# A change to a kernel

A Trainium2 kernel in Tile. Each change is traced through the code before it is run; then its result is given, and at the end why.

## The inputs

From the reference program:

~~~python
D_MODEL = 1024
BATCH = 1
SEQ = 2048
DEPTH = 1
GRID_W = 64
CTX_LEN = 256
HG_DIM = 128
HG_WIDTH = D_MODEL // 2
HG_HEADS = HG_WIDTH // HG_DIM
MLP_WIDTH = D_MODEL - HG_WIDTH
MLP_HEADS = 4
MLP_DIM = MLP_WIDTH // MLP_HEADS
MLP_CHUNK = 128
SCAN_CHUNK = 32
MIX_WIDTH = HG_WIDTH + MLP_WIDTH
PROJ_WIDTH = 5 * HG_WIDTH + 2 * MLP_WIDTH
D_FF = 2816
CONV_W = 3
EPS = 1e-6
kernel_name = "hybrid_hgrn2_gmlp_dit_prefix"
_drawn_inputs = setup_inputs
def setup_inputs(seed: int = 0) -> dict:
    key = jax.random.key(seed)
    ks = jax.random.split(key, 22)
    nrm = jax.random.normal
    L, D, F = DEPTH, D_MODEL, D_FF
    return {
        "x": nrm(ks[0], (BATCH, SEQ, D), jnp.float32),
        "c": nrm(ks[1], (BATCH, D), jnp.float32),
        "ctx": nrm(ks[2], (BATCH, CTX_LEN, D), jnp.float32),
        "c_ctx": nrm(ks[3], (D,), jnp.float32),
        "w_ada": nrm(ks[4], (L, D, 6 * D), jnp.float32) * (0.5 * D ** -0.5),
        "b_ada": nrm(ks[5], (L, 6 * D), jnp.float32) * 0.02,
        "norm_mix": 1.0 + 0.1 * nrm(ks[6], (L, D), jnp.float32),
        "norm_ffn": 1.0 + 0.1 * nrm(ks[7], (L, D), jnp.float32),
        "w_in": nrm(ks[8], (L, D, PROJ_WIDTH), jnp.float32) * D ** -0.5,
        "lb_logits_fwd": nrm(ks[9], (L, HG_WIDTH), jnp.float32),
        "lb_logits_bwd": nrm(ks[10], (L, HG_WIDTH), jnp.float32),
        "hg_norm": 1.0 + 0.1 * nrm(ks[11], (L, HG_WIDTH), jnp.float32),
        "sgu_norm_g": 1.0 + 0.1 * nrm(ks[12], (L, MLP_WIDTH), jnp.float32),
        "sgu_norm_b": 0.02 * nrm(ks[13], (L, MLP_WIDTH), jnp.float32),
        "w_spatial": nrm(ks[14], (L, MLP_HEADS, MLP_CHUNK, MLP_CHUNK), jnp.float32) * MLP_CHUNK ** -0.5,
        "b_spatial": 1.0 + 0.1 * nrm(ks[15], (L, MLP_HEADS, MLP_CHUNK), jnp.float32),
        "w_out": nrm(ks[16], (L, MIX_WIDTH, D), jnp.float32) * MIX_WIDTH ** -0.5,
        "w_up": nrm(ks[17], (L, D, 2 * F), jnp.float32) * D ** -0.5,
        "conv_w": nrm(ks[18], (L, CONV_W, CONV_W, F), jnp.float32) / CONV_W,
        "conv_b": 0.02 * nrm(ks[19], (L, F), jnp.float32),
        "w_down": nrm(ks[20], (L, F, D), jnp.float32) * F ** -0.5,
        "norm_final": 1.0 + 0.1 * nrm(ks[21], (D,), jnp.float32),
    }
def setup_inputs(seed=0):
    import zlib
    import numpy as np
    out = dict(_drawn_inputs(seed))
    spreads = {}
    factors = {'ctx': 200.0,
     'c_ctx': 123.725,
     'hg_norm': 3.737,
     'sgu_norm_g': 3.804,
     'sgu_norm_b': 25.181,
     'b_spatial': 3.641,
     'conv_b': 8.0}
    for name, (base, spread) in spreads.items():
        noise = np.random.default_rng([zlib.crc32(name.encode()), seed]).standard_normal(out[name].shape)
        drawn = base * np.exp(spread * noise) if base else spread * noise
        out[name] = __import__('jax').numpy.asarray(drawn.astype(out[name].dtype))
    for name, factor in factors.items():
        out[name] = (out[name] * factor).astype(out[name].dtype)
    return out
~~~

## The kernel

This version passes the check below. Parts that the changes do not touch are left out, as marked.

~~~python
from contextlib import ExitStack
import numpy as np
import concourse.bass as bass
from concourse import mybir
from concourse.masks import make_identity
from concourse._compat import with_exitstack
F32 = mybir.dt.float32
F32R = mybir.dt.float32r
BF16 = mybir.dt.bfloat16
U8 = mybir.dt.uint8
AF = mybir.ActivationFunctionType
ALU = mybir.AluOpType
PSUM = bass.MemoryType.PSUM
DRAM = bass.MemoryType.DRAM
P = 128
D = 1024
NK = D // P
SEQ = 2048
TH = SEQ // 2
NCH = TH // P
CTX = 256
HW = 512
NH = 4
FF = 2816
NF = FF // P
GW = 64
RH = TH // GW
EPS = 1e-6
LV = [1, 2, 4, 8, 16, 32, 64]
AL = 512
def level_masks():
    i = np.arange(P)
    m = []
    for b in LV:
        same = (i[:, None] // (2 * b)) == (i[None, :] // (2 * b))
        opp = (i[:, None] // b) != (i[None, :] // b)
        m.append(same & opp)
    m.append(np.eye(P, dtype=bool))
    return np.ascontiguousarray(np.stack(m, 1).reshape(P, 8 * P).astype(np.float32))
def view(t, off, dims):
    return bass.AP(t.tensor, t.offset + off, [list(t.ap[0])] + [list(d) for d in dims])
class Tensor:
    def __init__(self, engine):
        self.engine, self.t = engine, 0.0
    def matmul(self, out, lhsT, rhs, **kw):
        n = 1
        for _, count in rhs.ap[1:]:
            n *= count
        self.t += n / 2400 + 0.0135 if rhs.dtype == F32R else 2 * max(0.112, n / 1200 + 0.005)
        return self.engine.matmul(out, lhsT, rhs, **kw)
    def transpose(self, out, in_, identity):
        self.t += 0.109
        return self.engine.transpose(out, in_, identity)
@with_exitstack
def tile_trunk(ctx, tc, x, c, cx, c_ctx, w_ada, b_ada, norm_mix, norm_ffn, w_in, hg_norm, sgu_g, sgu_b,
               w_sp, b_sp, w_out, w_up, conv_w, conv_b, w_down, norm_final, masks, out):
    nc = tc.nc
    V, S, G, T = nc.vector, nc.scalar, nc.gpsimd, Tensor(nc.tensor)
    ld = nc.sync.dma_start
    st = nc.sync.dma_start
    x = x[0]
    w_ada, w_in, w_out, w_up, w_down = w_ada[0], w_in[0], w_out[0], w_up[0], w_down[0]
    cst = ctx.enter_context(tc.tile_pool(name="cst", bufs=1))
    dr = ctx.enter_context(tc.tile_pool(name="dr", bufs=1, space=DRAM))
    ident = cst.tile([P, P], F32, name="ident")
    make_identity(nc, ident)
    ones = cst.tile([P, P], F32, name="ones")
    G.memset(ones, 1.0)
    vec = cst.tile([P, 50], F32, name="vec")
    taps = cst.tile([P, 9 * NF], F32, name="taps")
    mhalf = cst.tile([P, 8], F32, name="mhalf")
    G.memset(mhalf, -0.5)
    nmix, nffn, hgn, sgg, sgb, cvb = (vec[:, 0:8], vec[:, 8:16], vec[:, 16:20], vec[:, 20:24], vec[:, 24:28], vec[:, 28:50])
    a1 = cst.tile([P, 2, 8], F32, name="a1")
    s1 = cst.tile([P, 2, 8], F32, name="s1")
    a2 = cst.tile([P, 8], F32, name="a2")
    s2 = cst.tile([P, 8], F32, name="s2")
    cs2 = cst.tile([P, 8, 2], F32, name="cs2")
    g_d = dr.tile([2, D], F32, name="g_d")
    oT_d = [dr.tile([P, NK, TH], F32, name=f"oT{hh}") for hh in range(2)]
    xh_d = dr.tile([P, NK, TH], F32, name="xh_d")
    xl_d = dr.tile([P, NK, TH], F32, name="xl_d")
    wo_d = dr.tile([P, NK, 2, D], F32, name="wo_d")
    xn_d = [dr.tile([P, D], F32, name=f"xn{i}") for i in range(2 * NCH)]
    def rstd(pool, ss, n, scale, bias=EPS):
        r = pool.tile([P, 8], F32, tag="rs", name="rs")
        G.tensor_scalar(out=r[:, :n], in0=ss, scalar1=scale, scalar2=bias, op0=ALU.mult, op1=ALU.add)
        r2 = pool.tile([P, 8], F32, tag="rs2", name="rs2")
        G.tensor_tensor(out=r2[:, :n], in0=r[:, :n], in1=mhalf[:, :n], op=ALU.pow)
        return r2
    def split(hi, lo, raw, eng=None):
        S.copy(hi, raw)
        (eng or G).tensor_sub(lo, raw, hi.bitcast(F32))
    def mm3(ps, lhi, llo, rhi, rlo, first, last):
        T.matmul(ps, lhi, rhi, start=first, stop=False)
        T.matmul(ps, lhi, rlo, start=False, stop=False)
        T.matmul(ps, llo, rhi, start=False, stop=last)
    class Pump:
        def __init__(self):
            self.tasks, self.soon, self.at = [], [], 0.0
        def add(self, g):
            self.tasks.append(g)
        def later(self, fn, wait):
            self.soon.append((T.t + wait, fn))
        def step(self):
            while self.tasks:
                try:
                    wait = next(self.tasks[0])
                except StopIteration:
                    self.tasks.pop(0)
                    continue
                self.at = T.t + wait
                return
        def slot(self):
            due = [fn for at, fn in self.soon if at <= T.t]
            self.soon = [e for e in self.soon if e[0] > T.t]
            for fn in due:
                fn()
            if self.tasks and T.t >= self.at:
                self.step()
        def drain(self):
            while self.tasks:
                self.step()
        def flush(self):
            while self.soon:
                todo, self.soon = self.soon, []
                for _, fn in todo:
                    fn()
    hg_q, bg_q = Pump(), Pump()
    def slot():
        hg_q.slot()
        bg_q.slot()
    es1, esh, esw = ExitStack(), ExitStack(), ExitStack()
    with es1:
        ps = es1.enter_context(tc.tile_pool(name="ps1", bufs=1, space=PSUM, reuse_waits="tile"))
        p1 = es1.enter_context(tc.tile_pool(name="p1", bufs=1, reuse_waits="tile"))
        pm = es1.enter_context(tc.tile_pool(name="pm", bufs=1, reuse_waits="tile"))
        ph = esh.enter_context(tc.tile_pool(name="ph", bufs=1, side="right", reuse_waits="tile"))
        xh = p1.tile([P, NK, TH], F32R, name="xh", align_bytes=AL)
        xl = p1.tile([P, NK, TH], F32R, name="xl", align_bytes=AL)
        wsT = pm.tile([P, NH, P], F32, name="wsT")
        rh = pm.tile([P, NH, P], F32, name="rh")
        msk = pm.tile([P, 8, P], U8, name="msk")
        hf = [pm.tile([P, P], F32, name=f"hf{h}") for h in range(NH)]
        hb = [pm.tile([P, P], F32, name=f"hb{h}") for h in range(NH)]
        tb0 = [pm.tile([P, NCH], F32, name=f"tb0_{h}") for h in range(NH)]
        def bank(tag):
            return ps.tile([P, 512], F32, tag=tag, name=tag, bufs={"pj": 3, "sc": 2, "mi": 3}[tag])
        def raw_tile():
            return p1.tile([P, D], F32, tag="raw", name="raw", bufs=3)
        w_n = [0]
        def load_w_in(col):
            raw = raw_tile().rearrange("p (k c) -> p k c", c=P)
            ld(raw, w_in[:, col:col + P].rearrange("(k p) c -> p k c", p=P))
            hi = p1.tile([P, NK, P], F32R, tag="whi", name="whi", bufs=2, align_bytes=AL)
            lo = p1.tile([P, NK, P], F32R, tag="wlo", name="wlo", bufs=2, align_bytes=AL)
            w_n[0] += 1
            split(hi, lo, raw, V if w_n[0] < 12 and w_n[0] % 2 else G)
            return hi, lo
        def x_norm(xs, tiles, n):
            ss = pm.tile([P, 8], F32, tag="xss", name="xss", bufs=2)
            for i in range(n):
                jk = pm.tile([P, D], BF16, tag="xjk", name="xjk")
                ld(xs[i], tiles[i])
                S.activation(jk, xs[i], AF.Square, accum_out=ss[:, i:i + 1])
            r = rstd(pm, ss[:, :n], n, 1.0 / D)
            for i in range(n):
                V.tensor_scalar(out=xs[i], in0=xs[i], scalar1=r[:, i:i + 1], scalar2=None, op0=ALU.mult)
        def x_mod(pt, which, k, hi, lo, n, eng):
            fl = pm.tile([P, 512], F32, tag="sig", name="xfl", bufs=2)
            V.tensor_scalar(out=fl[:, :n], in0=pt, scalar1=a1[:, which, k:k + 1], scalar2=s1[:, which, k:k + 1],
                            op0=ALU.mult, op1=ALU.add)
            split(hi, lo, fl[:, :n], eng)
        def rows_of(src, t0, n):
            return [src[(t0 + i) * P:(t0 + i + 1) * P, :] for i in range(n)]
        cc = pm.tile([P, 8, 2], F32, name="cc")
        ld(cc[:, :, 0], c[0].rearrange("(p k) -> p k", k=8))
        ld(cc[:, :, 1], c_ctx.rearrange("(p k) -> p k", k=8))
        sg = pm.tile([P, 8, 2], F32, name="sg")
# ... lines 180 to 184 left out
        def ctx_rows():
            x_norm(xc, rows_of(cx[0], 0, 2), 2)
            for k in range(NK):
                for i in range(2):
                    o = (k % 2) * 256 + i * P
                    T.transpose(pct[k // 2][:, o:o + P], xc[i][:, k * P:(k + 1) * P], ident)
        xg = [ph.tile([P, D], F32, tag=t, name="xg", bufs=2) for t in ("vt", "vt", "sgt", "sgt")]
        for e in range(8):
            wt = ph.tile([P, 8, 256], F32, tag="K" if e % 3 else "Q", name="wt", bufs=2 if e % 3 else 1, align_bytes=AL)
            ld(wt, wv[:, :, e * 256:(e + 1) * 256])
            if e == 0:
                rows = ph.tile([2, 2 * D], F32, tag="F", name="rows", align_bytes=AL)
                ld(rows, b_ada[0:1, :2 * D].broadcast_to([2, 2 * D]))
            if e == 3:
                vr = pm.tile([50, P], F32, tag="gu", name="vr", bufs=2)
# ... lines 200 to 221 left out
        chl = ph.tile([P, NK, CTX], F32R, tag="F", name="ch", align_bytes=AL)
        cll = ph.tile([P, NK, CTX], F32R, tag="Q", name="cl", align_bytes=AL)
# ... lines 224 to 226 left out
        def x_first(g0, xs):
            for k in range(NK):
                pt = bank("mi")
                for i in range(4):
                    T.transpose(pt[:, i * P:(i + 1) * P], xs[i][:, k * P:(k + 1) * P], ident)
                sl = slice(g0 * P, g0 * P + 512)
                x_mod(pt, 0, k, xh[:, k, sl], xl[:, k, sl], 512, V if k % 2 else G)
                if k % 2:
                    yield 1.6
        done = set()
        def x_start():
            xk = [ph.tile([P, 2, D], F32, tag="K", name="xk", bufs=2, align_bytes=AL) for i in range(2)]
            xs = [xk[i // 2][:, i % 2, :] for i in range(4)]
            yield from x_first(0, xg)
            done.add("x0a")
            x_norm(xs, rows_of(x, 4, 4), 4)
            yield 2.0
            yield from x_first(4, xs)
        def x_second():
            xk = ph.tile([P, 2, D], F32, tag="K", name="xk2", bufs=2, align_bytes=AL)
            sp = ph.tile([P, 4, 512], F32R, tag="K", name="sp", bufs=2, align_bytes=AL)
# ... lines 248 to 265 left out
        def misc():
            for l in range(0, 8, 4):
                mf = pm.tile([P, 4, P], F32, tag="gu", name="mf", bufs=2)
# ... lines 269 to 271 left out
            wsr = pm.tile([P, NH, P], F32, tag="nt", name="wsr", bufs=2)
            ld(wsr, w_sp[0].rearrange("h p q -> p h q"))
            bsb = pm.tile([P, NH, P], F32, tag="nt", name="bsb", bufs=2)
# ... lines 275 to 289 left out
            for i in range(2):
                tr = pm.tile([99, P], F32, tag="nt", name="tr", bufs=2)
# ... lines 292 to 296 left out
        def level_update(arr, W, B, tot, kk):
            n = W // (2 * B)
            nb = W // B
            o = view(arr, 0, [[2 * B, n], [W + B, 2], [1, B]])
            if kk:
                t = view(tot, nb + 1, [[2, n], [-(nb + 1), 2], [0, B]])
            else:
                t = view(tot, 1, [[2, n], [nb - 1, 2], [0, B]])
            V.tensor_mul(o, o, t)
        def next_tot(tot, W, B):
            nb = W // B
            od = B in (1, 4, 16, 64)
            t2 = ph.tile([P, 2 * (W // (2 if od else 4))], F32, tag=f"T{int(od)}", name="tot")
            t2 = t2[:, :nb].rearrange("p (d n) -> p d n", d=2)
            V.tensor_mul(t2, tot[:, :, 0::2], tot[:, :, 1::2])
            return t2
        def run_banks(banks, peek=None):
            keys = [(b[0], b[2]) for b in banks]
            cols = list(dict.fromkeys(keys))
# ... lines 316 to 318 left out
            for i, (col, n0, n, sink, pre) in enumerate(banks):
# ... lines 320 to 336 left out
                if keys[i] not in keys[i + 1:]:
                    nxt.pop(keys[i])
        def tile_banks(col, sink, W=TH, pre=None):
            return [(col, n0, min(512, W), sink, pre if n0 == 0 else None) for n0 in range(0, W, 512)]
        def sink_gate(F, K, d_t, d_k):
            def f(n0, n, pj):
                S.activation(F[:, d_t, n0:n0 + n], pj, AF.Sigmoid)
                S.activation(K[:, d_k, n0:n0 + n], pj, AF.Sigmoid, scale=-1.0)
            return f
        def sink_gate_x(F, K, d_t, d_k):
            def f(n0, n, pj):
                S.activation(F[:, d_t, n0:n0 + n], pj, AF.Sigmoid)
                if d_k == 0:
                    o = view(K, n0, [[2, n // 2], [TH + 1, 2]])
                else:
                    o = view(K, n0 + TH, [[2, n // 2], [1 - TH, 2]])
                S.activation(o, pj.rearrange("p (m h) -> p m h", h=2), AF.Sigmoid, scale=-1.0)
            return f
        def level_keys(K, B, tot):
            W, nb = TH, TH // B
            K2 = ph.tile([P, 2, W], F32, tag="K", name="K2", bufs=2, align_bytes=AL)
# ... lines 358 to 374 left out
        def sink_v(vt):
            def f(n0, n, pj):
                vc = pm.tile([P, 512], F32, tag="vv", name="vv", bufs=2)
                S.copy(vc[:, :n], pj)
                def g():
                    pt = bank("mi")
                    for i in range(n // P):
                        T.transpose(pt[:, i * P:(i + 1) * P], vc[:, i * P:(i + 1) * P], ident)
                    S.copy(vt[:, n0:n0 + n], pt[:, :n])
                hg_q.later(g, 2.2)
            return f
        def ctx_state(h, F, K, vt):
# ... lines 387 to 396 left out
            kt = ph.tile([P, 512], F32, tag="on", name="ckt", bufs=2)
# ... lines 398 to 404 left out
            for d, dst in ((0, hf[h]), (1, hb[h])):
                a, b = (0, 1) if d == 0 else (1, 0)
                t = ph.tile([P, P], F32, tag="cdh", name="cdh", bufs=2)
# ... lines 408 to 411 left out
        def need(q, what):
            while what not in done:
                assert q.tasks
                q.step()
        def marked(g, what):
            yield from g
            done.add(what)
        cS = ph.tile([P, 4, CTX], F32, tag="S", name="cS")
        cf = ph.tile([P, NCH + 1, P], F32, tag="fs", name="cf")
        cb = ph.tile([P, NCH + 1, P], F32, tag="bst", name="cb")
# ... lines 422 to 429 left out
            def pre(h=h):
                if h >= 2:
                    need(hg_q, ("ctx", h - 2))
                if h:
                    F, K, vt = sets[(h - 1) % 2]
                    hg_q.add(marked(ctx_state(h - 1, F, K, vt), ("ctx", h - 1)))
# ... lines 436 to 439 left out
        def ctx_last():
            hg_q.add(marked(ctx_state(NH - 1, *sets[1]), ("ctx", NH - 1)))
        qb_d = [dr.tile([P, TH], F32, name=f"qb{h}") for h in range(NH)]
        op_d = [dr.tile([P, TH], F32, name=f"op{h}") for h in range(NH)]
        dh_d = [dr.tile([P, TH], F32, name=f"dh{h}") for h in range(NH)]
        sg_d = [dr.tile([P, TH], F32, name=f"sg{h}") for h in range(NH)]
        def sgu(hh, h):
            z = {}
            def su(n0, n, pj):
                gu = pm.tile([P, 512], F32, tag="gu", name="gu", bufs=2)
                S.activation(gu, pj, AF.Gelu)
                while n0 not in z:
                    hg_q.flush()
                zt = z.pop(n0)
                G.tensor_mul(zt, zt, gu)
                st(oT_d[hh][:, 4 + h, n0:n0 + n], zt)
            def sv(n0, n, pj):
                gv = pm.tile([P, 512], F32, tag="vv", name="gv", bufs=2)
                S.activation(gv, pj, AF.Gelu)
                def ln():
# ... lines 460 to 462 left out
                    bs = pm.tile([P, 4, 6], F32, tag="bs", name="bs", bufs=2)
                    mv = pm.tile([P, 4, 2], F32, tag="mv", name="mv", bufs=2)
# ... lines 465 to 468 left out
                    nt = pm.tile([P, 512], F32, tag="nt", name="nt", bufs=2)
# ... lines 470 to 472 left out
                    def mix():
                        pz = bank("mi")
                        for i in range(4):
                            T.matmul(pz[:, i * P:(i + 1) * P], nt[:, i * P:(i + 1) * P], wsT[:, h, :],
                                     start=True, stop=True)
                        V.scalar_tensor_tensor(out=nt.rearrange("p (c q) -> p c q", q=P),
                                               in0=pz.rearrange("p (c q) -> p c q", q=P), scalar=sgg[:, h:h + 1],
                                               in1=view(rh, h * P, [[0, 4], [1, P]]), op0=ALU.mult, op1=ALU.add)
                        z[n0] = nt
# ... lines 482 to 484 left out
        def o_norm(o):
            ss = ph.tile([P, 4], F32, tag="oss", name="oss", bufs=2)
            for i in range(4):
                jk = ph.tile([P, P], BF16, tag="ojk", name="ojk", bufs=2)
                S.activation(jk, o[:, i * P:(i + 1) * P], AF.Square, accum_out=ss[:, i:i + 1])
            r = rstd(ph, ss, 4, 1.0 / P)
            on = ph.tile([P, 512], F32, tag="on", name="on", bufs=2)
            V.tensor_mul(on.rearrange("p (c q) -> p c q", q=P), o.rearrange("p (c q) -> p c q", q=P),
                         view(r, 0, [[1, 4], [0, P]]))
            return on
        def o_gate(hh, h, g0, on, sg):
            pt = bank("mi")
            for i in range(4):
                T.transpose(pt[:, i * P:(i + 1) * P], on[:, i * P:(i + 1) * P], ident)
            ot = pm.tile([P, 512], F32, tag="ot", name="ot", bufs=2)
            V.scalar_tensor_tensor(out=ot, in0=pt, scalar=hgn[:, h:h + 1], in1=sg[:, g0:g0 + 512],
                                   op0=ALU.mult, op1=ALU.mult)
            st(oT_d[hh][:, h, g0:g0 + 512], ot)
# ... lines 503 to 515 left out
        def hg(hh, h, F, K, qs, vt, sgt):
            kd = ph.tile([P, TH], F32, tag="T1", name="kd")
            G.tensor_add(kd, K[:, 0, :], K[:, 1, :])
            Q = ph.tile([P, 2, TH], F32, tag="Q", name="Q", align_bytes=AL)
# ... lines 520 to 522 left out
            sc = ph.tile([P, NCH, P], F32, tag="S", name="sc")
# ... lines 524 to 532 left out
            for l, B in enumerate(LV):
# ... lines 534 to 546 left out
                K = level_keys(K, B, tot)
                tot = next_tot(tot, TH, B)
                yield 4.2
            kt = ph.tile([P, 2, TH], F32, tag="K", name="kt", bufs=2, align_bytes=AL)
# ... lines 551 to 559 left out
            fs = ph.tile([P, NCH + 1, P], F32, tag="fs", name="fs")
            bs_ = ph.tile([P, NCH + 1, P], F32, tag="bst", name="bs_")
# ... lines 562 to 579 left out
            for g in range(0, NCH, 4):
# ... lines 581 to 591 left out
                else:
                    ot = pm.tile([P, 512], F32, tag="ot", name="op", bufs=2)
# ... lines 594 to 601 left out
        def deferred(h):
            t = ph.tile([P, 2, TH], F32, tag="Q", name="Qb", align_bytes=AL)
            Qb, sgt = t[:, 0, :], t[:, 1, :]
            op = ph.tile([P, TH], F32, tag="S", name="op")
            bs_ = ph.tile([P, NCH + 1, P], F32, tag="bst", name="bs2")
# ... lines 607 to 627 left out
        def ada_block(e):
            col = 2 * D + e * 512
            acc = pm.tile([P, 512], F32, tag="acc", name="acc")
# ... lines 631 to 642 left out
            if e in (0, 1, 6, 7):
                T.matmul(pa[:1, :], ones[:, :1], acc, start=True, stop=True)
                gr = pm.tile([P, 512], F32, tag="ot", name="gr", bufs=2)
# ... lines 646 to 656 left out
        def w_out_ops():
            for k in range(NK):
                for n in range(2):
# ... lines 660 to 665 left out
                    hi = pm.tile([P, 512], F32, tag="acc", name="wo_hi")
# ... lines 667 to 671 left out
        def silu(dst, scale):
            def f(n0, n, pj):
                t = pm.tile([P, 512], F32, tag="sig", name="sig", bufs=2)
                S.activation(t, pj, AF.Sigmoid)
                V.scalar_tensor_tensor(out=dst[:, n0:n0 + n], in0=pj, scalar=scale, in1=t, op0=ALU.mult, op1=ALU.mult)
            return f
        def head(hh, h):
# ... lines 679 to 681 left out
            def pre_v():
                if before[0] >= 0:
                    need(hg_q, (before[0], before[1], "end"))
                t["sgt"] = ph.tile([P, TH], F32, tag="sgt", name="sgt", bufs=2)
                t["vt"] = ph.tile([P, TH], F32, tag="vt", name="vt", bufs=2)
            def pre_q():
                if prev[0] >= 0:
                    need(hg_q, (prev[0], prev[1], "diag"))
                t["qs"] = ph.tile([P, TH], F32, tag="qs", name="qs")
            def pre_g():
                if prev[0] >= 0:
                    need(hg_q, (prev[0], prev[1], "keys"))
                else:
                    need(bg_q, "x1")
                    for e in range(8):
                        bg_q.add(ada_block(e))
                    bg_q.add(w_out_ops())
                t["F"] = ph.tile([P, 2, TH], F32, tag="F", name="F", align_bytes=AL)
                t["K"] = ph.tile([P, 2, TH], F32, tag="K", name="K", bufs=2, align_bytes=AL)
            def post():
                hg_q.add(marked(hg(hh, h, t["F"], t["K"], t["qs"], t["vt"], t["sgt"]), (hh, h, "end")))
                if hh == 1:
                    hg_q.add(deferred(h))
# ... lines 705 to 710 left out
        def sgu_banks(hh, h):
            t = {}
            def pre():
                need(bg_q, "misc")
                t["s"] = sgu(hh, h)
            cu, cv = 5 * HW + h * P, 6 * HW + h * P
            return tile_banks(cv, lambda: t["s"][1], TH, pre) + tile_banks(cu, lambda: t["s"][0])
        def with_post(banks, post):
            col, n0, n, sink, pre = banks[0]
            def both():
                post()
                if pre is not None:
                    pre()
            return [(col, n0, n, sink, both)] + banks[1:]
# ... lines 725 to 728 left out
        seq = []
# ... lines 730 to 737 left out
        def sgu_part(hh, h, which):
            if (hh, h) not in half_s:
                half_s[hh, h] = sgu_banks(hh, h)
            return half_s[hh, h][:2] if which == "v" else half_s[hh, h][2:]
# ... lines 742 to 753 left out
        for q in range(0, TH, 512):
            for k in range(0, NK, 2):
                ld(xh[:, k:k + 2, q:q + 512].bitcast(F32), xh_d[:, k:k + 2, q:q + 512])
                ld(xl[:, k:k + 2, q:q + 512].bitcast(F32), xl_d[:, k:k + 2, q:q + 512])
        seq = []
        for item in "f0 b0 f1 v0 b1 f2 u0 b2 f3 b3 v1 u1 v2 u2 v3 u3".split():
            h = int(item[1])
            if item[0] == "f":
                front, back, head_post = head(1, h)
                part = front
            else:
                part = back if item[0] == "b" else sgu_part(1, h, item[0])
            seq += with_post(part, post)
            post = head_post if item[0] == "b" else lambda: None
        wo, pw_box = {}, []
        def open_wo():
            hg_q.drain()
            bg_q.drain()
            esh.close()
            pw = esw.enter_context(tc.tile_pool(name="pw", bufs=1, side="right", reuse_waits="tile"))
            pw_box.append(pw)
            wo["h"] = pw.tile([P, NK, D], F32R, name="woh", align_bytes=AL)
            wo["l"] = pw.tile([P, NK, D], F32R, name="wol", align_bytes=AL)
            wo["o"] = lambda: pw.tile([P, 2, NK, P], F32R, tag="o", name="o", align_bytes=AL)
            def load():
                for k in range(NK):
                    ld(wo["h"][:, k, :].bitcast(F32), wo_d[:, k, 0, :])
                    ld(wo["l"][:, k, :].bitcast(F32), wo_d[:, k, 1, :])
                    yield 4.0
                raw = raw_tile().rearrange("p (k c) -> p k c", c=P)
                ld(raw, oT_d[0][:, :, 0:P])
                yield 3.0
                wo["o0"] = wo["o"]()
                split(wo["o0"][:, 0], wo["o0"][:, 1], raw, V)
                yield 0.0
            bg_q.add(load())
            bg_q.rate = 1.0
        i = len(seq) - 6
        pre0 = seq[i][4]
        def wo_hook():
            if pre0 is not None:
                pre0()
            open_wo()
        seq[i] = (*seq[i][:4], wo_hook)
        run_banks(seq)
        bg_q.drain()
        hg_q.flush()
    esx, esp = ExitStack(), ExitStack()
    px = esx.enter_context(tc.tile_pool(name="px", bufs=1, reuse_waits="tile"))
    ps2 = esp.enter_context(tc.tile_pool(name="ps2", bufs=1, space=PSUM, reuse_waits="tile"))
    NR = 4
    xah = px.tile([P, NR, 4, 512], F32R, name="xah", align_bytes=AL)
    xal = px.tile([P, NR - 1, 4, 512], F32R, name="xal", align_bytes=AL)
    def ubank():
        return ps2.tile([P, 512], F32, tag="up", name="up", bufs=4)
    def dbank():
        return ps2.tile([P, 2, 512], F32, tag="dn", name="dn", bufs=2)
    def a_tiles():
        return tuple(px.tile([P, 4, P], F32R, tag=w, name=w, bufs=4, align_bytes=AL) for w in ("Ah", "Al"))
    def v_tile():
        return px.tile([P, TH + GW], F32, tag="cv", name="cv", bufs=3)
    def c_tile():
        return px.tile([P, NK, P], F32R, tag="fl", name="fl", bufs=2, align_bytes=AL)
    def raw_tile2():
        return px.tile([P, 4, 2 * P], F32, tag="raw", name="raw", bufs=4)
    class Unit:
        def __init__(self, hh, kind, p):
            self.hh, self.kind, self.f = hh, kind, 2 * p
            self.raw, self.A, self.s1 = [], {}, None
        def load_half(self, k):
            col = self.f * P + (FF if self.kind == "g" else 0)
            raw = raw_tile2()
            ld(raw, w_up[k * 512:(k + 1) * 512, col:col + 2 * P].rearrange("(k p) c -> p k c", p=P))
            self.raw.append(raw)
        def load(self):
            for k in range(2):
                self.load_half(k)
        def prep(self, i):
            a11, a21 = self.raw[0][:, :, :P], self.raw[0][:, :, P:]
            a12, a22 = self.raw[1][:, :, :P], self.raw[1][:, :, P:]
            self.A[i] = a_tiles()
            if i == 1:
                self.s1 = c_tile()[:, :4, :].bitcast(F32)
                G.tensor_add(self.s1, a21, a22)
                G.tensor_sub(a21, a11, a21)
                G.tensor_sub(a11, self.s1, a11)
            hi, lo = self.A[i]
            src = (a11, a12, a11, self.s1, a21, a12, a22)[i]
            split(hi, lo, src)
            if i == 1:
                G.tensor_sub(a12, a12, a11)
    units = []
    for hh in range(2):
        order = [("g", 0), ("g", 1)]
        for p in range(2, NF // 2):
            order += [("g", p), ("a", p - 2)]
        order += [("a", NF // 2 - 2), ("a", NF // 2 - 1)]
        units += [Unit(hh, *o) for o in order]
    prods = []
    first = [(0, 1, 2, 4, 8, 10, 12), (3, 5, 6, 7, 9, 11, 13)]
    for n, u in enumerate(units):
        at = first[n] if n < 2 else [14 * (n // 2) + 2 * i + 3 * (n % 2) for i in range(7)]
        prods += [(at[i], u, i) for i in range(7)]
    prods = [(u, i) for _, u, i in sorted(prods, key=lambda t: t[0])]
    LOOK = 3
# ... lines 859 to 863 left out
    yd = [dr.tile([P, 2, 7, 4, 512], F32, name=f"yd{hh}") for hh in range(2)]
    def prep(n):
        if n < len(prods):
            prods[n][0].prep(prods[n][1])
            for u in raw_at.get(n, ()):
                u.load()
    with tc.tile_pool(name="po", bufs=1, reuse_waits="tile") as po:
        def second_norm(hh, g0, xs, ss, bank_):
# ... lines 872 to 876 left out
            for k in range(4):
# ... lines 878 to 891 left out
                hi = px.tile([P, 7, P], F32R, tag="yst", name="yst", bufs=2, align_bytes=AL)
# ... lines 893 to 902 left out
        tiles = [(0, g) for g in range(NCH)] + [(1, g) for g in range(NCH)]
        def fetch_o(t):
            hh, g = tiles[t]
            raw = raw_tile2().rearrange("p a b -> p (a b)").rearrange("p (k c) -> p k c", c=P)
            ld(raw, oT_d[hh][:, :, g * P:(g + 1) * P])
            return raw
        def split_o(t, raw):
            o = po.tile([P, 2, NK, P], F32R, tag="o", name="o", align_bytes=AL) if t % 2 else wo["o"]()
            split(o[:, 0], o[:, 1], raw, V)
            return o
        def fetch_x(t):
            xt = raw_tile2()
            ld(xt.rearrange("p a b -> p (a b)"), x[t * P:(t + 1) * P, :])
            return xt.rearrange("p a b -> p (a b)")
        nt_ = len(tiles)
        raw_o = {1: fetch_o(1)}
        xts = {0: fetch_x(0)}
        ops = {0: wo["o0"]}
        xs = []
        for t, (hh, g) in enumerate(tiles):
            if g % 2 == 0:
                ss = px.tile([P, 2], F32, tag="ss", name="ss", bufs=2)
# ... lines 925 to 957 left out
    gs_d = [dr.tile([P, 2, GW], F32, name=f"gs{f}") for f in range(NF)]
    as_d = [dr.tile([P, GW], F32, name=f"as{f}") for f in range(NF)]
    m_d = [dr.tile([P, SEQ], F32, name=f"m{f}") for f in range(NF)]
    pf = esx.enter_context(tc.tile_pool(name="pf", bufs=1, reuse_waits="tile"))
    B = [[xah[:, i] if i < NR else None, xal[:, i] if i < NR - 1 else None] for i in range(7)]
    far = [(i, w) for i in range(7) for w in range(2) if B[i][w] is None]
    for i, w in far:
        B[i][w] = pf.tile([P, 4, 512], F32R, name=f"y{'hl'[w]}{i}", align_bytes=AL if (i, w) == far[0] else None)
    def load_b(hh, i, w):
        ld(B[i][w].bitcast(F32), yd[hh][:, w, i])
    for i, w in far:
        load_b(0, i, w)
    RW = GW + 2
    gp = [pf.tile([P, RH + 2, RW], F32, name=f"gp{i}") for i in range(4)]
    for i in range(2):
        G.memset(gp[i], 0.0)
    def g_rows(hh, f, n2):
        return view(gp[f % 4], (1 + 2 * n2) * RW + 1, [[4 * RW, 4], [RW, 2], [1, GW]])
    def v_cols(hh, f, n2):
        return view(vals[hh, f], hh * GW + n2 * P, [[2 * P, 4], [1, P]])
    vals, work, tapped = {}, [], set()
    out_v = [0]
    def edge(hh, f):
        e = edges[:, f % 4]
        if hh:
            ld(e[:, 0, :], gs_d[f][:, 1, :])
            ld(e[:, 1, :], as_d[f])
        return e
    def conv(hh, f, e):
        gt = gp[f % 4]
        cp = dbank().rearrange("p a b -> p (a b)")
        cr = cp.rearrange("p (r c) -> p r c", c=GW)
        S.activation(cr, gt[:, 0:RH, 0:GW], AF.Identity, bias=cvb[:, f:f + 1], scale=taps[:, f:f + 1])
        yield
        for t in range(1, 9):
            V.scalar_tensor_tensor(out=cr, in0=gt[:, t // 3:t // 3 + RH, t % 3:t % 3 + GW],
                                   scalar=taps[:, t * NF + f:t * NF + f + 1], in1=cr, op0=ALU.mult, op1=ALU.add)
            yield
        if hh:
            for t in range(6, 9):
                V.scalar_tensor_tensor(out=e[:, 0, :], in0=gt[:, 1, t % 3:t % 3 + GW],
                                       scalar=taps[:, t * NF + f:t * NF + f + 1], in1=e[:, 0, :],
                                       op0=ALU.mult, op1=ALU.add)
        tapped.add((hh, f))
        while out_v[0] == 3:
            yield "full"
        out_v[0] += 1
        vt = v_tile()
        if hh == 0:
            S.activation(vt[:, :TH - GW], cp[:, :TH - GW], AF.Gelu)
            S.copy(e[:, 0, :], cp[:, TH - GW:])
            S.dma_start(gs_d[f][:, 1, :], e[:, 0, :])
            G.memset(vt[:, TH - GW:TH], 1.0)
        else:
            S.activation(vt[:, GW:], cp, AF.Gelu)
            S.activation(e[:, 0, :], e[:, 0, :], AF.Gelu)
            G.tensor_mul(vt[:, :GW], e[:, 0, :], e[:, 1, :])
        vals[hh, f] = vt
        yield
    def conv_step():
        while work:
            for w in work[:2]:
                try:
                    if next(w) != "full":
                        return True
                except StopIteration:
                    work.remove(w)
                    break
            else:
                return False
        return False
    def need(which, key):
        while key not in which:
            assert conv_step()
    def put_m(hh, f):
        vt = vals[hh, f]
        if hh == 0:
            st(m_d[f][:, :TH - GW], vt[:, :TH - GW])
            st(as_d[f], vt[:, TH - GW:TH])
        else:
            st(m_d[f][:, TH - GW:], vt)
        out_v[0] -= 1
    def quad(p, kind):
        return p.rearrange("p (j c) -> p j c", c=P) if kind == "a" else p.rearrange("p (j r c) -> p j r c", r=2, c=GW)
    def after(u, i, p):
        hh, f, kind = u.hh, u.f, u.kind
        if i == 0:
            t = pf.tile([P, 2 * 512], F32, tag="keep", name="keep", bufs=2)
# ... lines 1046 to 1054 left out
        c, n2, add = {1: (0, 0, u.u), 4: (1, 1, u.u3), 5: (0, 1, u.u3), 6: (1, 0, u.u)}[i]
# ... lines 1056 to 1059 left out
        else:
# ... lines 1061 to 1067 left out
            else:
                V.tensor_add(add, p, add)
                G.tensor_mul(o, quad(add, kind), o)
                put_m(hh, f + c)
        if kind == "g" and i == 4:
            V.tensor_add(u.u, p, u.u)
        if kind == "g" and i == 6:
            for ff in (f, f + 1):
                if hh == 0:
                    st(gs_d[ff][:, 0, :], gp[ff % 4][:, RH, 1:GW + 1])
                else:
                    ld(gp[ff % 4][:, 0, 1:GW + 1], gs_d[ff][:, 0, :])
                work.append(conv(hh, ff, edge(hh, ff)))
    last_use = {}
    for n, (u, i) in enumerate(prods):
        if u.hh == 0:
            last_use[i] = n
    for n, (u, i) in enumerate(prods):
        p = ubank()
        hi, lo = u.A[i]
        for k in range(4):
            mm3(p, hi[:, k, :], lo[:, k, :], B[i][0][:, k, :], B[i][1][:, k, :], k == 0, k == 3)
            bg_q.slot()
        if n == 6:
            bg_q.drain()
        if n == 7:
            edges = px.tile([P, 7, P], F32R, tag="yst", name="edges", bufs=2, align_bytes=AL).bitcast(F32)
# ... lines 1095 to 1103 left out
        conv_step() and conv_step()
    while conv_step():
        pass
    esx.close()
    esp.close()
    with tc.tile_pool(name="pd", bufs=1, reuse_waits="tile") as pd_, \
            tc.tile_pool(name="ps3", bufs=1, space=PSUM, reuse_waits="tile") as ps3:
        wd = [tuple(pd_.tile([P, D], F32R, name=f"w{w}{f}") for w in "hl") for f in range(NF)]
        g2b = pd_.tile([P, D], F32, name="g2b")
        nfb = pd_.tile([P, D], F32, name="nfb")
        ms = {}
        todo = [(tg, f) for tg in range(4) for f in range(NF)]
        def fetch_m():
            if not todo:
                return
            tg, f = todo.pop(0)
            if tg == 0:
                raw = pd_.tile([P, D], F32, tag="xt", name="raw", bufs=3)
                ld(raw, w_down[f * P:(f + 1) * P, :])
                split(*wd[f], raw, V)
            mh = pd_.tile([P, 512], F32R, tag="mh", name="mh", bufs=2)
            ml = pd_.tile([P, 512], F32R, tag="ml", name="ml", bufs=2)
            raw = pd_.tile([P, D], F32, tag="xt", name="raw", bufs=3)[:, :512]
            ld(raw, m_d[f][:, tg * 512:(tg + 1) * 512])
            split(mh, ml, raw, V)
            ms[tg, f] = mh, ml
        def finish(ti, pd):
            xt = pd_.tile([P, D], F32, tag="xt", name="xt", bufs=3)
            ld(xt, xn_d[ti])
            pd = pd.rearrange("p a b -> p (a b)")
            V.tensor_mul(pd, pd, g2b)
            V.tensor_add(xt, pd, xt)
            ss = pd_.tile([P, 1], F32, tag="ss", name="ss", bufs=2)
            S.activation(pd, xt, AF.Square, accum_out=ss)
            r = rstd(pd_, ss, 1, 1.0 / D)
            V.scalar_tensor_tensor(out=xt, in0=xt, scalar=r[:, 0:1], in1=nfb, op0=ALU.mult, op1=ALU.mult)
            st(out[ti * P:(ti + 1) * P, :], xt)
        fetch_m()
        ld(g2b, g_d[1:2, :].broadcast_to([P, D]))
        ld(nfb, norm_final.rearrange("(o d) -> o d", o=1).broadcast_to([P, D]))
        for tg in range(4):
            pds = [ps3.tile([P, 2, 512], F32, tag="dn", name="dn", bufs=4) for i in range(4)]
            def down(i, f):
                m, w = ms[tg, f], wd[f]
                for n in range(2):
                    mm3(pds[i][:, n, :], m[0][:, i * P:(i + 1) * P], m[1][:, i * P:(i + 1) * P],
                        w[0][:, n * 512:(n + 1) * 512], w[1][:, n * 512:(n + 1) * 512], f == 0, f == NF - 1)
            for f in range(NF - 2):
                fetch_m()
                for i in range(4):
                    down(i, f)
            fetch_m()
            for i in range(4):
                for f in range(NF - 2, NF):
                    down(i, f)
                finish(tg * 4 + i, pds[i])
            fetch_m()
_INS = ["x", "c", "ctx", "c_ctx", "w_ada", "b_ada", "norm_mix", "norm_ffn", "w_in", "hg_norm", "sgu_norm_g", "sgu_norm_b",
        "w_spatial", "b_spatial", "w_out", "w_up", "conv_w", "conv_b", "w_down", "norm_final"]
def kernel(**inputs):
    import concourse.bacc as _bacc
    import concourse.tile as _tile
    from concourse.bass_utils import run_bass_kernel_spmd as _run
    nc = _bacc.Bacc("TRN2", target_bir_lowering=False, num_devices=1)
    arrays = {f"in_{n}_dram": np.ascontiguousarray(inputs[n]) for n in _INS}
    arrays["in_masks_dram"] = level_masks()
    args = [nc.dram_tensor(n, a.shape, mybir.dt.from_np(a.dtype), kind="ExternalInput").ap() for n, a in arrays.items()]
    out = nc.dram_tensor("out_0_dram", (1, SEQ, D), F32, kind="ExternalOutput").ap()
    with _tile.TileContext(nc) as tc:
        tile_trunk(tc, *args, out[0])
    r = _run(nc, [arrays], core_ids=[0])
    return r.results[0]["out_0_dram"]
~~~

## The check

Each version is built for the chip and then run in the instruction-level simulator with its race detector on. The run must end, and the outputs must be finite and agree with the reference within bounds. A version can fail by a data race, a semaphore race, a deadlock, NaN or inf, wrong values, a read of memory that it has not written, or a refusal by the build. The simulator fills memory that was never written with NaN and refuses most reads of bytes that still belong to an earlier tile. Tile gives a tile its slot at its first write; tiles of one tag take their slots in the order in which the code first writes them, while other ready work may be reordered; a deadlock over slots is found when the kernel is built. The race detector takes semaphore waits and drains, with what follows from them, as order. Queue order serves between TensorE's matmuls and transposes, except in the row-tile case below; on another engine it does not order a compute instruction's write after an earlier compute instruction's read, whatever the distance. It also counts as data races, when nothing orders them, two engines on one PSUM bank and 32-partition quadrant, reads included; two matmuls from different row tiles of one tiling mode into one bank and quadrant; and two Pool instructions in which different Q7 cores both read or both write the same 16 partitions, the cores being counted from each operand's start partition. A wait on an engine's compute instruction covers its earlier compute instructions. Most reads of SBUF or PSUM bytes last written under another tensor's name are refused, padding included.

## Change 1, to the kernel above

~~~diff
--- before.py
+++ after.py
@@ -799,11 +799,12 @@
         bg_q.drain()
         hg_q.flush()
     esx, esp = ExitStack(), ExitStack()
+    pb = ctx.enter_context(tc.tile_pool(name="pb", bufs=1, reuse_waits="tile"))
     px = esx.enter_context(tc.tile_pool(name="px", bufs=1, reuse_waits="tile"))
     ps2 = esp.enter_context(tc.tile_pool(name="ps2", bufs=1, space=PSUM, reuse_waits="tile"))
     NR = 4
-    xah = px.tile([P, NR, 4, 512], F32R, name="xah", align_bytes=AL)
-    xal = px.tile([P, NR - 1, 4, 512], F32R, name="xal", align_bytes=AL)
+    xah = pb.tile([P, NR, 4, 512], F32R, tag="xah", name="xah", align_bytes=AL)
+    xal = pb.tile([P, NR - 1, 4, 512], F32R, tag="xal", name="xal", align_bytes=AL)
     def ubank():
         return ps2.tile([P, 512], F32, tag="up", name="up", bufs=4)
     def dbank():
@@ -1078,10 +1079,41 @@
                 else:
                     ld(gp[ff % 4][:, 0, 1:GW + 1], gs_d[ff][:, 0, :])
                 work.append(conv(hh, ff, edge(hh, ff)))
+    wd, ms, raws, g2 = {}, {}, {}, []
+    NX = NR + NR - 1
+    def wd_tile(f):
+        if f in (0, NR):
+            tag, n = ("xah", NR) if f == 0 else ("xal", NR - 1)
+            t = pb.tile([P, n, 2, D], F32R, tag=tag, name="wd_" + tag, align_bytes=AL)
+            for i in range(n):
+                wd[f + i] = t[:, i, 0, :], t[:, i, 1, :]
+        elif f >= NX:
+            wd[f] = tuple(pd_.tile([P, D], F32R, name=f"w{w}{f}") for w in "hl")
+        return wd[f]
+    def load_w(f, raw):
+        ld(raw, w_down[f * P:(f + 1) * P, :])
+        raws["w", f] = raw
+    def load_m(tg, f, raw):
+        ld(raw, m_d[f][:, tg * 512:(tg + 1) * 512])
+        raws[tg, f] = raw
+    def cast_w(f):
+        raw = raws.pop(("w", f))
+        V.tensor_mul(raw, raw, g2[0])
+        split(*wd_tile(f), raw, V)
+    def cast_m(tg, f, hi, lo):
+        split(hi, lo, raws.pop((tg, f)), V)
+        ms[tg, f] = hi, lo
+    def down(pds, i, tg, f, halves=(0, 1)):
+        m, w = ms[tg, f], wd[f]
+        for n in halves:
+            mm3(pds[i][:, n, :], m[0][:, i * P:(i + 1) * P], m[1][:, i * P:(i + 1) * P],
+                w[0][:, n * 512:(n + 1) * 512], w[1][:, n * 512:(n + 1) * 512], f == 0, f == NF - 1)
     last_use = {}
     for n, (u, i) in enumerate(prods):
         if u.hh == 0:
             last_use[i] = n
+    NP = len(prods)
+    assert max(n for n, (u, i) in enumerate(prods) if i < NR) == NP - 6
     for n, (u, i) in enumerate(prods):
         p = ubank()
         hi, lo = u.A[i]
@@ -1101,63 +1133,117 @@
             for w in range(2):
                 load_b(1, i, w)
         prep(n + LOOK)
+        if n == NP - 5:
+            g2.append(c_tile().rearrange("p a b -> p (a b)").bitcast(F32))
+            ld(g2[0], g_d[1:2, :].broadcast_to([P, D]))
+            for f in range(2):
+                load_w(f, raw_tile2().rearrange("p a b -> p (a b)"))
+                load_m(0, f, raw_tile2()[:, 0:2, :].rearrange("p a b -> p (a b)"))
+        if n in (NP - 3, NP - 2):
+            cast_w(n - NP + 3)
+            cast_m(0, n - NP + 3, *(t.rearrange("p a b -> p (a b)") for t in a_tiles()))
         conv_step() and conv_step()
     while conv_step():
         pass
+    esp.close()
+    ps3 = ctx.enter_context(tc.tile_pool(name="ps3", bufs=1, space=PSUM, reuse_waits="tile"))
+    def groups():
+        return [ps3.tile([P, 2, 512], F32, tag="dn", name="dn", bufs=4) for i in range(4)]
+    pds = groups()
+    for f in range(2):
+        for i in range(4):
+            down(pds, i, 0, f)
     esx.close()
-    esp.close()
-    with tc.tile_pool(name="pd", bufs=1, reuse_waits="tile") as pd_, \
-            tc.tile_pool(name="ps3", bufs=1, space=PSUM, reuse_waits="tile") as ps3:
-        wd = [tuple(pd_.tile([P, D], F32R, name=f"w{w}{f}") for w in "hl") for f in range(NF)]
-        g2b = pd_.tile([P, D], F32, name="g2b")
-        nfb = pd_.tile([P, D], F32, name="nfb")
-        ms = {}
-        todo = [(tg, f) for tg in range(4) for f in range(NF)]
-        def fetch_m():
-            if not todo:
-                return
-            tg, f = todo.pop(0)
+    pd_ = ctx.enter_context(tc.tile_pool(name="pd", bufs=1, reuse_waits="tile"))
+    def row_tile():
+        return pd_.tile([P, D], F32, tag="xt", name="xt", bufs=3)
+    def vec_tile(src):
+        t = pd_.tile([P, D], F32, tag="vb", name="vb")
+        ld(t, src.broadcast_to([P, D]))
+        return t
+    seq = [(tg, f) for tg in range(4) for f in range(NF)]
+    def load(n):
+        if n < len(seq):
+            tg, f = seq[n]
             if tg == 0:
-                raw = pd_.tile([P, D], F32, tag="xt", name="raw", bufs=3)
-                ld(raw, w_down[f * P:(f + 1) * P, :])
-                split(*wd[f], raw, V)
-            mh = pd_.tile([P, 512], F32R, tag="mh", name="mh", bufs=2)
-            ml = pd_.tile([P, 512], F32R, tag="ml", name="ml", bufs=2)
-            raw = pd_.tile([P, D], F32, tag="xt", name="raw", bufs=3)[:, :512]
-            ld(raw, m_d[f][:, tg * 512:(tg + 1) * 512])
-            split(mh, ml, raw, V)
-            ms[tg, f] = mh, ml
-        def finish(ti, pd):
-            xt = pd_.tile([P, D], F32, tag="xt", name="xt", bufs=3)
-            ld(xt, xn_d[ti])
-            pd = pd.rearrange("p a b -> p (a b)")
-            V.tensor_mul(pd, pd, g2b)
-            V.tensor_add(xt, pd, xt)
-            ss = pd_.tile([P, 1], F32, tag="ss", name="ss", bufs=2)
-            S.activation(pd, xt, AF.Square, accum_out=ss)
-            r = rstd(pd_, ss, 1, 1.0 / D)
-            V.scalar_tensor_tensor(out=xt, in0=xt, scalar=r[:, 0:1], in1=nfb, op0=ALU.mult, op1=ALU.mult)
-            st(out[ti * P:(ti + 1) * P, :], xt)
-        fetch_m()
-        ld(g2b, g_d[1:2, :].broadcast_to([P, D]))
-        ld(nfb, norm_final.rearrange("(o d) -> o d", o=1).broadcast_to([P, D]))
-        for tg in range(4):
-            pds = [ps3.tile([P, 2, 512], F32, tag="dn", name="dn", bufs=4) for i in range(4)]
-            def down(i, f):
-                m, w = ms[tg, f], wd[f]
-                for n in range(2):
-                    mm3(pds[i][:, n, :], m[0][:, i * P:(i + 1) * P], m[1][:, i * P:(i + 1) * P],
-                        w[0][:, n * 512:(n + 1) * 512], w[1][:, n * 512:(n + 1) * 512], f == 0, f == NF - 1)
-            for f in range(NF - 2):
-                fetch_m()
-                for i in range(4):
-                    down(i, f)
-            fetch_m()
+                load_w(f, row_tile())
+            load_m(tg, f, pd_.tile([P, 512], F32, tag="mr", name="mr", bufs=2))
+    def cast(n):
+        if n < len(seq):
+            tg, f = seq[n]
+            if tg == 0:
+                cast_w(f)
+            cast_m(tg, f, *(pd_.tile([P, 512], F32R, tag=t, name=t, bufs=2) for t in ("mh", "ml")))
+    xts = {}
+    def residual(ti, halves=None):
+        xts[ti] = halves or [row_tile()]
+        w = D // len(xts[ti])
+        for j, t in enumerate(xts[ti]):
+            ld(t, xn_d[ti][:, j * w:j * w + w])
+    def finish(ti, pd):
+        xt = xts.pop(ti)
+        ss = pd_.tile([P, 2], F32, tag="ss", name="ss", bufs=3)
+        w = D // len(xt)
+        pd = pd.rearrange("p a b -> p (a b)")
+        for j, t in enumerate(xt):
+            sl = slice(j * w, j * w + w)
+            V.tensor_add(t, pd[:, sl], t)
+            S.activation(pd[:, sl], t, AF.Square, accum_out=ss[:, j:j + 1])
+        yield
+        if len(xt) > 1:
+            V.tensor_add(ss[:, 0:1], ss[:, 0:1], ss[:, 1:2])
+        r = rstd(pd_, ss[:, 0:1], 1, 1.0 / D)
+        for j, t in enumerate(xt):
+            sl = slice(j * w, j * w + w)
+            V.scalar_tensor_tensor(out=t, in0=t, scalar=r[:, 0:1], in1=g2[0][:, sl], op0=ALU.mult, op1=ALU.mult)
+            st(out[ti * P:(ti + 1) * P, sl], t)
+        yield
+    g2[0] = vec_tile(g_d[1:2, :])
+    load(2)
+    load(3)
+    cast(2)
+    fin = []
+    for n in range(2, len(seq)):
+        tg, f = seq[n]
+        if f == NF - 1 and tg == 3:
+            residual(15, [pd_.tile([P, 512], F32, tag="mr", name="mr", bufs=2) for i in range(2)])
+        load(n + 2)
+        if tg and f < 2:
+            if f == 0:
+                pds = groups()
+                cast(n + 1)
+                for g in fin:
+                    next(g)
+                fin = []
+            else:
+                for ff, tiles_ in ((0, (0, 1, 2)), (1, (0, 1, 2)), (0, (3,)), (1, (3,))):
+                    for i in tiles_:
+                        down(pds, i, tg, ff)
+                cast(n + 1)
+            continue
+        cast(n + 1)
+        if f == NF - 2:
+            for i in range(3):
+                residual(tg * 4 + i)
+        if f < NF - 1:
             for i in range(4):
-                for f in range(NF - 2, NF):
-                    down(i, f)
-                finish(tg * 4 + i, pds[i])
-            fetch_m()
+                down(pds, i, tg, f)
+            continue
+        if tg == 0:
+            g2[0] = vec_tile(norm_final.rearrange("(o d) -> o d", o=1))
+        for i in range(4):
+            last = tg == 3 and i == 3
+            for h in ((0,), (1,)) if last else ((0, 1),):
+                down(pds, i, tg, f, h)
+            if i == 3 and not last:
+                residual(tg * 4 + 3)
+            g = finish(tg * 4 + i, pds[i])
+            next(g)
+            for o in fin:
+                next(o)
+            fin = [g]
+    for g in fin:
+        next(g)
 _INS = ["x", "c", "ctx", "c_ctx", "w_ada", "b_ada", "norm_mix", "norm_ffn", "w_in", "hg_norm", "sgu_norm_g", "sgu_norm_b",
         "w_spatial", "b_spatial", "w_out", "w_up", "conv_w", "conv_b", "w_down", "norm_final"]
 def kernel(**inputs):
~~~

### Trace

**1. The hunks, in order.**
- Hunk 1: a new SBUF pool `pb` goes into `ctx` below `px`. `xah` (4·4·512·4 = 32 KiB) and `xal` (24 KiB) move into it under explicit tags.
- Hunk 2: helpers `wd_tile`, `load_w`, `load_m`, `cast_w`, `cast_m` and `down`, plus an assert on `prods`. The gate `g2` is folded into `w_down`.
- Hunk 3, in the product loop: at `NP - 5`, one `c_tile` and four `raw_tile2`. At `NP - 3` and `NP - 2`, casts into `pb` and `a_tiles`.
- Hunk 3, after the loop: `esp` closes, `ps3` opens, 8 early `down` calls run, `esx` closes and `pd_` opens. A new pipelined loop follows, with tags `xt`, `vb`, `mr`, `mh`, `ml`, `ss`, and `finish` becomes a generator.

**2. The assert.** There are 44 units and 308 products. For n = 42 the keys are 294+2i, and for n = 43 they are 297+2i. From the end: 309 (43, i=6), 307 (43, i=5), 306 (42, i=6), 305 (43, i=4), 304 (42, i=5), 303 (43, i=3). The last i < 4 is therefore at `NP - 6`, and the assert holds.

**3. Does `wd_xah` overwrite operands still in use?** The first write is `S.copy` in `cast_w(0)` at `NP - 3`. `B[0..3][0]` is `xah`, last read at product `NP - 6`, earlier in the code. Tag `xah` has one slot, and its release waits for all accessors, those matmuls included. `xal` serves i = 0..2 only, and `wd_xal` is first written at `cast_w(4)`. The shapes [4,2,1024] and [4,4,512] both hold 8192 elements; for `xal` both hold 6144. `wd[1]` exists once f = 0 has filled `wd[0..3]`; `cast_w(4)` fills 4..6, and f ≥ 7 comes from `pd_`, which is bound by then. Each `wd[f]` pair is fully written by `split` before `down` reads it. Closed.

**4. The four `raw` slots at `NP - 5`.** The tag has 4 slots, held by units 42 and 43. `prep` source tiles are `raw[0]` for i = 0, 2, 4 and `raw[1]` for i = 1, 5, 6.
- Unit 42's i=6 is product `NP - 3`, prepared at `NP - 6`.
- Unit 43's i=4 is `NP - 4`, prepared at `NP - 7`, which frees its `raw[0]`.
- Unit 43's i=6 is `NP - 1`, prepared in trip `NP - 4`, after the block at `NP - 5` in the code.

So the fourth new tile, for `load_m(0, 1)`, waits on a read that the code writes later. Is that a cycle? The reader is `S.copy` and `G.tensor_sub` into a new `Ah`/`Al` pair. That pair's slot comes from product `NP - 5`, already written. Nothing in this `prep` reads the pending load or any later transfer on the sync queue: its raw data arrived earlier. The `Ah` tile of `NP - 1` is also first written before those of `cast_m`. Other ready work may pass the blocked load, so it only waits. No cycle.

**5. `Ah`/`Al` and `fl` slots.** At `NP - 3` the four `Ah` tiles belong to products `NP - 4` to `NP - 1`. The cast takes the slot of `NP - 4`, finished in code order; at `NP - 2` it takes that of `NP - 3`. The `fl` tile for `g2` follows the `s1` tiles of units 42 and 43, last read when i = 3 is prepared, at the latest in trip `NP - 9`. `after` and `second_norm` are partly left out, so other `fl` users cannot be excluded from print; nothing printed holds one.

**6. Data read early.** `load_m(0, 0)` and `load_m(0, 1)` read `m_d[f][:, 0:512]`, written by `put_m` for hh = 0 as `[:, :960]`, before the hh = 1 products. `g_d` comes from `ada_block` (partly left out), whose queue was drained before `px`. The raw m view `[:, 0:2, :]` is 512 wide, matching the 512-wide cast tiles.

**7. PSUM handover.** `ps2` used 4 + 2·2 = 8 banks; `ps3` uses 4·2 = 8. `while conv_step()` empties the convolutions before `esp.close()`. Each half n of a `pds` tile is its own bank, with `first` at f = 0 and `last` at f = 21, so no group clears another's bits. The Trainium skill states that a `first_mm` clear covers the whole 2 KiB bank over the written quadrants; here one bank holds one group.

**8. Pools and space.** `esx.close()` frees `pf` and `px` above `pb`, and `pd_` then sits on `pb`. Before: 22·8 KiB weights + 8 + 12 + 8 = 204 KiB. After: 56 + 15·8 + 12 (`xt`) + 4 (`vb`) + 4 (`mr`) + 8 = 204 KiB = 208,896 bytes. The printed `cst` tiles add 512+512+200+792+32+64+64+32+32+64 = 2304. `ss`, `rs` and `rs2` add about 160 even with each tile padded to 32, and alignment up to 511 once. That is about 211,900, below about 208 KiB. The growth against the passing version is small: a third `ss` slot, and at most one alignment gap. Closed.

**9. First trips of the new loop.** `load(2)`, `load(3)`, `cast(2)` fill two `xt` and two `mr`. At n = 2, `load(4)` takes the third `xt` and the `mr` freed by `cast(2)`; `cast(3)` takes the second `mh`; `down` uses `mh` 2. At n = 3, `cast(4)` takes the `mh` freed by n = 2's matmuls. No holder is needed later than its successor's write.

**10. Group boundary, n = 20 to 24.** n = 20: `cast(21)` is the last `cast_w`, then three residuals take the `xt` slots of finished weight rows. n = 21: `vec_tile(norm_final)` reuses `vb` after that last `cast_w`. At i = 3 the fourth residual needs a slot, and finishes 0 and 1 are complete by then, since `next(o)` ran at i = 1 and i = 2. n = 22: four new `dn` tiles are requested, `cast(23)` takes the `mh` of n = 21, and the last finish completes. n = 23: both f = 0 and f = 1 matmuls run, f = 0 first for each tile; only then does `cast(24)` reuse an `mh`. The new `dn` slots wait for `V.tensor_add` and `S.activation` on the old ones, both already written. No cycle.

**11. Last trip, n = 87.** Both `mr` tiles are free, as `cast(87)` ran at n = 86 and no loads remain. `residual(15, ...)` loads 512 columns into each. `down` runs each half, then `finish` writes `ss[:, 0]` and `ss[:, 1]` and adds them. With one part, only column 0 is written and only `ss[:, 0:1]` is read. The final `for g in fin` stores the last tile.

**12. Arithmetic and legality.** Scaling column d of `w_down` by `g2[d]` before the product equals scaling the product's column afterwards; rounding once in fp32 before the hi/lo split is harmless. `g2[0]` is the gate for every `cast_w` and `norm_final` for every `finish` second stage, since the first such stage follows the rebind at n = 21. `V.tensor_add(t, pd[:, sl], t)` has one PSUM input, as the Trainium skill's PSUM page requires of VectorE, and the Square result goes to PSUM as fp32. No Pool instruction touches PSUM.

**13. Weighing.** No fault follows from the printed lines. The riskiest new access is the fourth `raw` tile at `NP - 5`, claimed while unit 43 still needs its source. It closes because `prods[n][0].prep(prods[n][1])` for `NP - 1` depends on nothing behind that load. The reuse of `xah` is closed by the assert at `NP - 6`. The forecast is a pass, with a remainder for the omitted users of `fl`.

Verdict before the run: it passes the check (chance of passing: 85 in 100).

### Result

The version passed the check. It also gave the right result on a Trainium2 chip.

## Why change 1 passed

A near version deadlocked:

~~~text
DeadlockException: Deadlock detected!
Tile vb_17803 (needed by I-17804, InstDMACopy from kernel.py::1163) is waiting for a slot of tag 'vb' (without tag= or offset=, a tile's tag is its name) of pool 'pd' (bufs=1); all of that tag's slots are held by vb_17080.
Tile xt_17725 (needed by I-17726, InstDMACopy from kernel.py::1095) is waiting for a slot of tag 'xt' (without tag= or offset=, a tile's tag is its name) of pool 'pd' (bufs=3); all of that tag's slots are held by xt_17719, xt_17721, xt_17723.
[cut]
~~~

From that version to this one:

~~~diff
--- before.py
+++ after.py
@@ -83,10 +83,9 @@
     wo_d = dr.tile([P, NK, 2, D], F32, name="wo_d")
     xn_d = [dr.tile([P, D], F32, name=f"xn{i}") for i in range(2 * NCH)]
-    def rstd(pool, ss, n, scale, bias=EPS, eng=None):
+    def rstd(pool, ss, n, scale, bias=EPS):
         r = pool.tile([P, 8], F32, tag="rs", name="rs")
-        e = eng or G
-        e.tensor_scalar(out=r[:, :n], in0=ss, scalar1=scale, scalar2=bias, op0=ALU.mult, op1=ALU.add)
+        G.tensor_scalar(out=r[:, :n], in0=ss, scalar1=scale, scalar2=bias, op0=ALU.mult, op1=ALU.add)
         r2 = pool.tile([P, 8], F32, tag="rs2", name="rs2")
-        e.tensor_tensor(out=r2[:, :n], in0=r[:, :n], in1=mhalf[:, :n], op=ALU.pow)
+        G.tensor_tensor(out=r2[:, :n], in0=r[:, :n], in1=mhalf[:, :n], op=ALU.pow)
         return r2
     def split(hi, lo, raw, eng=None):
@@ -1194,5 +1193,5 @@
         if len(xt) > 1:
             V.tensor_add(ss[:, 0:1], ss[:, 0:1], ss[:, 1:2])
-        r = rstd(pd_, ss[:, 0:1], 1, 1.0 / D, eng=V)
+        r = rstd(pd_, ss[:, 0:1], 1, 1.0 / D)
         for j, t in enumerate(xt):
             sl = slice(j * w, j * w + w)
@@ -1207,7 +1206,4 @@
     for n in range(2, len(seq)):
         tg, f = seq[n]
-        if f == NF - 3:
-            for i in range(3):
-                residual(tg * 4 + i)
         if f == NF - 1 and tg == 3:
             residual(15, [pd_.tile([P, 512], F32, tag="mr", name="mr", bufs=2) for i in range(2)])
@@ -1227,4 +1223,7 @@
             continue
         cast(n + 1)
+        if f == NF - 2:
+            for i in range(3):
+                residual(tg * 4 + i)
         if f < NF - 1:
             for i in range(4):
~~~

The closest place is the three-slot tag `xt`, shared by weight rows (`load_w(f, row_tile())`) and residual rows. A residual row frees its slot only in the second stage of `finish`, after the f = 21 matmuls, and those need `wd[21]` from `cast_w(21)`. Every weight row must therefore be first written before three residuals take all the slots.

The printed order does this. At n = 19 `load(n + 2)` writes row 21; at n = 20 `cast(n + 1)` reads it; only then does `if f == NF - 2:` call `residual` three times.

The near version ran its residuals at `f == NF - 3`, ahead of `load(n + 2)`. At n = 19 they take all three slots and row 21 comes fourth. The message fits: `xt_17725` waits while `xt_17719`, `xt_17721` and `xt_17723` hold every slot. Counted from the hunk headers, line 1095 of the near version is the `ld` in `load_w`, so the waiting tile is a weight row, by code order row 21; the three holders just before it are then the residuals. `vb_17803`, likely `norm_final`, waits on `vb_17080`, likely the gate that `cast_w(21)` must still read.

The deciding rule is given with the check: tiles of one tag are first written in code order. The message confirms it. That deadlock is found at build, so nothing of the near version reached a chip.

The trace in hindsight. The forecast was right. Step 10 decided it: "`cast(21)` is the last `cast_w`, then three residuals take the `xt` slots", and the fourth residual follows finishes 0 and 1. It also placed the `vb` rebind after the last gate reader, the first wait in the message. Recounted: 308 products with the last i < 4 at `NP - 6`, 8 PSUM banks on each side, 204 KiB in both layouts, 2304 bytes of printed `cst`.

Step 5 left other users of `fl` open behind `after` and `second_norm`, and step 6 rested on `ada_block` for `g_d`. The clean build and run settle both for this version, and the space total of step 8.

To carry over. When prefetched rows share a tag with rows held until a later stage, write out the first writes in code order and check that the last row the stage depends on gets its slot before the long-held rows fill the tag.
